# A change to a kernel

A Trainium2 kernel in Tile. Each change is traced through the code before it is run; then its result is given, and at the end why.

## The inputs

From the reference program:

~~~python
D_MODEL = 1024
BATCH = 1
SEQ = 256
DEPTH = 1
D_MIX = D_MODEL
D_A = D_MIX // 2
D_B = D_MIX - D_A
HEAD_CH = 64
N_HEADS_A = D_A // HEAD_CH
N_HEADS_B = D_B // HEAD_CH
CONV_A_WIDTH = 3
CONV_B_WIDTH = 31
D_IN = 3 * D_A + 2 * D_B
N_GROUPS = 4
EXPERTS_PER_GROUP = 8
N_EXPERTS = N_GROUPS * EXPERTS_PER_GROUP
TOP_K_IN_GROUP = 2
D_EXPERT = D_MODEL // 2
EPS = 1e-6
kernel_name = "hybrid_shortconv_conformer_hmoe_encoder"
_drawn_inputs = setup_inputs
def setup_inputs(seed: int = 0) -> dict:
    key = jax.random.key(seed)
    ks = jax.random.split(key, 20)
    f32 = jnp.float32
    nrm = lambda k, shape, scale: jax.random.normal(k, shape, f32) * scale
    L = DEPTH
    return {
        "x": jax.random.normal(ks[0], (BATCH, SEQ, D_MODEL), f32),
        "norm_mix_g": 1.0 + nrm(ks[1], (L, D_MODEL), 0.02),
        "w_in": nrm(ks[2], (L, D_MODEL, D_IN), D_MODEL ** -0.5),
        "conv_a_w": nrm(ks[3], (L, CONV_A_WIDTH, D_A), CONV_A_WIDTH ** -0.5),
        "conv_b_w": nrm(ks[4], (L, CONV_B_WIDTH, D_B), CONV_B_WIDTH ** -0.5),
        "conv_b_bias": nrm(ks[5], (L, D_B), 0.02),
        "ln_b_g": 1.0 + nrm(ks[6], (L, D_B), 0.02),
        "ln_b_b": nrm(ks[7], (L, D_B), 0.02),
        "beta_a": 1.0 + nrm(ks[8], (L, D_A), 0.02),
        "beta_b": 1.0 + nrm(ks[9], (L, D_B), 0.02),
        "w_out": nrm(ks[10], (L, D_MIX, D_MODEL), D_MIX ** -0.5),
        "norm_ffn_g": 1.0 + nrm(ks[11], (L, D_MODEL), 0.02),
        "w_route_group": nrm(ks[12], (L, D_MODEL, N_GROUPS), D_MODEL ** -0.5),
        "b_route_group": nrm(ks[13], (L, N_GROUPS), 0.01),
        "w_route_expert": nrm(ks[14], (L, D_MODEL, N_EXPERTS), D_MODEL ** -0.5),
        "b_route_expert": nrm(ks[15], (L, N_EXPERTS), 0.01),
        "w1": nrm(ks[16], (L, N_EXPERTS, D_MODEL, D_EXPERT), D_MODEL ** -0.5),
        "w3": nrm(ks[17], (L, N_EXPERTS, D_MODEL, D_EXPERT), D_MODEL ** -0.5),
        "w2": nrm(ks[18], (L, N_EXPERTS, D_EXPERT, D_MODEL), D_EXPERT ** -0.5),
        "norm_final_g": 1.0 + nrm(ks[19], (D_MODEL,), 0.02),
    }
def setup_inputs(seed=0):
    import zlib
    import numpy as np
    out = dict(_drawn_inputs(seed))
    spreads = {}
    factors = {'ln_b_g': 3.265,
     'ln_b_b': 3.61,
     'beta_a': 3.465,
     'beta_b': 3.23,
     'norm_ffn_g': 2.863,
     'b_route_group': 8.0,
     'b_route_expert': 4.232,
     'norm_final_g': 2.838}
    for name, (base, spread) in spreads.items():
        noise = np.random.default_rng([zlib.crc32(name.encode()), seed]).standard_normal(out[name].shape)
        drawn = base * np.exp(spread * noise) if base else spread * noise
        out[name] = __import__('jax').numpy.asarray(drawn.astype(out[name].dtype))
    for name, factor in factors.items():
        out[name] = (out[name] * factor).astype(out[name].dtype)
    return out
~~~

## The kernel

This version passes the check below. Lines that stand in the diff are not repeated here, as marked.

~~~python
from contextlib import ExitStack
import concourse.bass as bass
import concourse.tile as tile
from concourse import mybir
from concourse.bass import ds
# ... lines 6 to 11 stand in the diff
AF = mybir.ActivationFunctionType
OP = mybir.AluOpType
AX = mybir.AxisListType
PSUM = bass.MemoryType.PSUM
P = 128
T = 256
D = 1024
KD = D // P
CM = 512
NB = CM // P
E_ALL = 32
GRP = 4
EPG = E_ALL // GRP
F = 512
KF = F // P
CAP = 64
EPS = 1e-6
NEG = -1e30
BIG = 1024.0
RING = 20
WA, WB = 3, 31
HALO = (WB - 1) // 2
@with_exitstack
def encoder_kernel(ctx, tc, x, norm_mix_g, w_in, conv_a_w, conv_b_w, conv_b_bias, ln_b_g, ln_b_b,
                   beta_a, beta_b, w_out, norm_ffn_g, w_route_group, b_route_group,
                   w_route_expert, b_route_expert, w1, w3, w2, norm_final_g, out):
    nc = tc.nc
    PE, V, S, G = nc.tensor, nc.vector, nc.scalar, nc.gpsimd
    ring = ctx.enter_context(tc.tile_pool(name="ring", bufs=RING))
# ... lines 41 to 46 stand in the diff
    COL = {"i": 0, "b": 1, "c": 2, "v": 3, "g": 4}
    for name in "gvcib":
        c0 = COL[name] * CM
# ... lines 50 to 56 stand in the diff
    w2_v = w2[0].rearrange("e (p k) d -> e p k d", k=KF)
    for pr in range(E_ALL // 2):
        for nm, wv, hk in (("w1", w1_v, 4), ("w3", w3_v, 4), ("w2", w2_v, 2)):
            for h in range(2):
# ... lines 61 to 123 stand in the diff
    G.iota(ioe, pattern=[[1, E_ALL]], base=0, channel_multiplier=0, allow_small_or_imprecise_dtypes=True)
    gid = cst.tile([P, GRP, EPG], FT, name="gid")
    G.iota(gid, pattern=[[1, GRP], [0, EPG]], base=0, channel_multiplier=0,
           allow_small_or_imprecise_dtypes=True)
# ... lines 128 to 148 stand in the diff
        for k in range(KD):
            o = pt[k // 2][:, (k % 2) * T + h * P:(k % 2) * T + h * P + P]
            PE.matmul(o, xk[:, k], dg[:, h], start=True, stop=True)
    for k in range(KD):
        o = pt[k // 2][:, (k % 2) * T:(k % 2) * T + T]
        if k % 2:
# ... lines 155 to 357 stand in the diff
    iotab = iota
    def onehot(pr, sc):
        g = wk.tile([P, 2, 2 * CAP], FT, name="gt", bufs=3)
        for h in range(2):
            for e in range(2):
                n = 2 * pr + e
                V.tensor_scalar(g[:, h, e * CAP:(e + 1) * CAP], iotab, pm[:, h, n:n + 1], sc(h, n),
                                op0=OP.is_equal, op1=OP.mult)
        return g
    def gather(pr):
        g = onehot(pr, lambda h, n: r2[:, h:h + 1])
        xg = wk.tile([P, KD, 2 * CAP], FT, name="xg")
        for q in range(2):
            p = ps.tile([P, 4, P], FT, name="gp", tag="mm")
            for k in range(4):
                for h in range(2):
                    xk = x1[:, h].rearrange("p (d k) -> p k d", k=KD)
                    PE.matmul(p[:, k], xk[:, 4 * q + k], g[:, h], start=(h == 0), stop=(h == 1))
            V.tensor_tensor(xg[:, 4 * q:4 * q + 4], p,
                            g2[:, 4 * q:4 * q + 4, None].to_broadcast([P, 4, P]), op=OP.mult)
        return xg
    xgs = {0: gather(0)}
    w12 = cst.tile([P, 2, 2], FT, name="w12")
    pe_ = cst.tile([P, 2, GRP], FT, name="pe_")
    psel = cst.tile([P, 2], FT, name="psel")
    ngm = cst.tile([P, 2], FT, name="ngm")
    nem = cst.tile([P, 2], FT, name="nem")
    V.tensor_scalar(ngm, gm[:, :, 0], -1.0, None, op0=OP.mult)
    V.tensor_scalar(nem, em[:, :, 0], -1.0, None, op0=OP.mult)
    for h in range(2):
        S.activation(pe_[:, h], lg[:, h, 0:GRP], AF.Exp, bias=ngm[:, h:h + 1], accum_out=psel[:, h:h + 1])
        S.activation(w12[:, h], em[:, h, 0:2], AF.Exp, bias=nem[:, h:h + 1])
    wsum = cst.tile([P, 2], FT, name="wsum")
    V.tensor_tensor(wsum, w12[:, :, 0], w12[:, :, 1], op=OP.add)
    V.tensor_tensor(wsum, wsum, psel, op=OP.mult)
# ... lines 393 to 400 stand in the diff
    PE.matmul(cnt, ones_bf, mb[:, 1], start=False, stop=True)
    cmax = cst.tile([P, 1], FT, name="cmax")
    V.tensor_reduce(out=cmax, in_=cnt, axis=AX.X, op=OP.max)
    cint = cst.tile([P, 1], I32, name="cint")
    V.tensor_copy(cint, cmax)
    accm = acc_tiles()
    NP = E_ALL // 2
    def spread(pr):
        g = onehot(pr, lambda h, n: cw[:, h, n:n + 1])
        p = ps.tile([P, 2, P], FT, name="gwp", tag="mm")
        for h in range(2):
            PE.transpose(p[:, h], g[:, h], ident)
        gw = wk.tile([P, 2, P], FT, name="gw")
        S.copy(gw, p)
        return gw
    def hidden(pr):
        xg = xgs.pop(pr)
        hs = []
        for nm in ("w1", "w3"):
            p = ps.tile([P, F], FT, name="ph", tag="h")
            for k in range(KD):
                for e in range(2):
                    w = tiles[nm, 2 * pr + e, k // 4]
                    PE.matmul(p[e * CAP:(e + 1) * CAP], xg[:, k, e * CAP:(e + 1) * CAP], w[:, k % 4],
                              start=(k == 0), stop=(k == KD - 1))
            hs.append(p)
            if nm == "w1":
                sl = wk.tile([P, F], FT, name="sl", bufs=1)
                S.activation(sl, p, AF.Silu)
        a = wk.tile([P, F], FT, name="a")
        V.tensor_tensor(a, hs[1], sl, op=OP.mult)
        return a
    def turn(a):
        p = ps.tile([P, KF, P], FT, name="tp", tag="mm")
        ak = a.rearrange("p (f k) -> p k f", k=KF)
        for k in range(KF):
            PE.transpose(p[:, k], ak[:, k], ident)
        at = wk.tile([P, KF, P], FT, name="at")
        V.tensor_copy(at, p)
        return at
    def down(pr, at):
        ys = []
        for nh in range(2):
            p = ps.tile([P, 512], FT, name="yp", tag="mm")
            for k in range(KF):
                for e in range(2):
                    w = tiles["w2", 2 * pr + e, k // 2]
                    PE.matmul(p[e * CAP:(e + 1) * CAP], at[:, k, e * CAP:(e + 1) * CAP],
                              w[:, k % 2, nh * 512:(nh + 1) * 512], start=(k == 0), stop=(k == KF - 1))
            ysb = wk.tile([P, 512], FT, name="ysb", bufs=3)
            S.copy(ysb, p)
            ys.append(ysb)
        return ys
    def combine(pr, gw, ys):
        for h in range(2):
            for nh in range(2):
                PE.matmul(accm[h][nh], gw[:, h], ys[nh], start=(pr == 0), stop=(pr == NP - 1))
    def general():
        top = nc.values_load(cint[0:1, 0:1], min_val=0, max_val=T)
        with tc.If(top > CAP):
            cr = wk.tile([P, 2, E_ALL], FT, name="cr", bufs=1)
            V.tensor_scalar(cr, pm, float(CAP), None, op0=OP.is_ge)
            V.tensor_tensor(cr, cr, cw, op=OP.mult)
            cr2 = wk.tile([P, 2, E_ALL], FT, name="cr2", bufs=1)
            tT = ring.tile([P, KD, T], FT, name="tT", tag="wt")
            dg2 = wk.tile([P, 2, P], FT, name="dg2", bufs=1)
            for h in range(2):
                V.tensor_scalar(dg2[:, h], ident, r2[:, h:h + 1], None, op0=OP.mult)
                xk = x1[:, h].rearrange("p (d k) -> p k d", k=KD)
                for k in range(KD):
                    p = ps.tile([P, P], FT, name="ftp", tag="mm")
                    PE.matmul(p, xk[:, k], dg2[:, h], start=True, stop=True)
                    V.tensor_scalar(tT[:, k, h * P:(h + 1) * P], p, g2[:, k:k + 1], None, op0=OP.mult)
            with tc.For_i(0, E_ALL) as e:
                def fetch(wv, k, n):
                    ts = []
                    for h in range(2):
                        t = ring.tile([P, 2048], FT, name="ft", tag="wt")
                        tv = t.rearrange("p (a b) -> p a b", b=n)
                        nc.sync.dma_start(out=tv, in_=wv[ds(e, 1)][0][:, h * (k // 2):(h + 1) * (k // 2), :])
                        ts.append(tv)
                    return ts
                f1 = fetch(w1_v, KD, F)
                f3 = fetch(w3_v, KD, F)
                f2 = fetch(w2_v, KF, D)
                for h in range(2):
                    hs = []
                    for f in (f1, f3):
                        p = ps.tile([P, F], FT, name="fh", tag="h")
                        for k in range(KD):
                            PE.matmul(p, tT[:, k, h * P:(h + 1) * P], f[k // 4][:, k % 4],
                                      start=(k == 0), stop=(k == KD - 1))
                        hs.append(p)
                    sl = wk.tile([P, F], FT, name="sl", bufs=1)
                    S.activation(sl, hs[0], AF.Silu)
                    a = wk.tile([P, F], FT, name="a")
                    V.scalar_tensor_tensor(a, hs[1], cr[:, h, 0:1], sl, op0=OP.mult, op1=OP.mult)
                    at = turn(a)
                    for nh in range(2):
                        p = ps.tile([P, 512], FT, name="fy", tag="mm")
                        for k in range(KF):
                            PE.matmul(p, at[:, k], f2[k // 2][:, k % 2, nh * 512:(nh + 1) * 512],
                                      start=(k == 0), stop=(k == KF - 1))
                        sl_ = slice(nh * 512, (nh + 1) * 512)
                        V.tensor_tensor(x1[:, h, sl_], p, x1[:, h, sl_], op=OP.add)
                V.tensor_copy(cr2[:, :, 0:E_ALL - 1], cr[:, :, 1:E_ALL])
                V.tensor_copy(cr[:, :, 0:E_ALL - 1], cr2[:, :, 0:E_ALL - 1])
# ... lines 508 to 516 stand in the diff
            gfb = ring.tile([P, 2048], FT, name="gfb", tag="wt")[:, 0:D]
            for nh in range(2):
# ... lines 519 to 533 stand in the diff
        for nh in range(2):
            sl = slice(nh * 512, (nh + 1) * 512)
            V.tensor_tensor(x1[:, h, sl], accm[h][nh], x1[:, h, sl], op=OP.add)
        jk = wk.tile([P, KD, 2 * CAP], FT, name="xg")
        S.activation(jk.rearrange("p a b -> p (a b)"), x1[:, h], AF.Square, accum_out=ss[:, h:h + 1])
        S.activation(r2[:, h:h + 1], ss[:, h:h + 1], AF.Sqrt, bias=epst, scale=1.0 / D)
        V.reciprocal(r2[:, h:h + 1], r2[:, h:h + 1])
        V.scalar_tensor_tensor(x1[:, h], x1[:, h], r2[:, h:h + 1], gfb, op0=OP.mult, op1=OP.mult)
        nc.sync.dma_start(out=ov[:, h], in_=x1[:, h])
_INS = ["x", "norm_mix_g", "w_in", "conv_a_w", "conv_b_w", "conv_b_bias", "ln_b_g", "ln_b_b",
        "beta_a", "beta_b", "w_out", "norm_ffn_g", "w_route_group", "b_route_group",
        "w_route_expert", "b_route_expert", "w1", "w3", "w2", "norm_final_g"]
_OUTS = [((1, 256, 1024), "float32")]
def kernel(**inputs):
    import numpy as _np
    import concourse.bacc as _bacc
    import concourse.tile as _tile
    from concourse.bass_utils import run_bass_kernel_spmd as _run
    nc = _bacc.Bacc("TRN2", target_bir_lowering=False, num_devices=1)
    arrays, args = {}, []
    for name in _INS:
        a = _np.ascontiguousarray(inputs[name])
        arrays[f"in_{name}_dram"] = a
        args.append(nc.dram_tensor(f"in_{name}_dram", a.shape, mybir.dt.from_np(a.dtype), kind="ExternalInput").ap())
    for i, (shape, dtype) in enumerate(_OUTS):
        dt = mybir.dt.from_np(_np.dtype(dtype))
        args.append(nc.dram_tensor(f"out_{i}_dram", shape, dt, kind="ExternalOutput").ap())
    with _tile.TileContext(nc) as tc:
        encoder_kernel(tc, *args)
    r = _run(nc, [arrays], core_ids=[0])
    got = tuple(r.results[0][f"out_{i}_dram"] for i in range(len(_OUTS)))
    return got[0]
~~~

## The check

Each version is built for the chip and then run in the instruction-level simulator with its race detector on. The run must end, and the outputs must be finite and agree with the reference within bounds. A version can fail by a data race, a semaphore race, a deadlock, NaN or inf, wrong values, a read of memory that it has not written, or a refusal by the build. The simulator fills memory that was never written with NaN and refuses most reads of bytes that still belong to an earlier tile. Tile gives a tile its slot at its first write; tiles of one tag take their slots in the order in which the code first writes them, while other ready work may be reordered; a deadlock over slots is found when the kernel is built.

## Change 1, to the kernel above

~~~diff
--- before.py
+++ after.py
@@ -6,6 +6,7 @@
 from concourse.masks import make_identity
 from concourse._compat import with_exitstack
 FT = mybir.dt.float32
+FR = mybir.dt.float32r
 BF = mybir.dt.bfloat16
 I32 = mybir.dt.int32
 U32 = mybir.dt.uint32
@@ -41,6 +42,9 @@
     cst = ctx.enter_context(tc.tile_pool(name="cst", bufs=1))
     pacc = ctx.enter_context(tc.tile_pool(name="pacc", bufs=1, space=PSUM))
     ps = ctx.enter_context(tc.tile_pool(name="ps", bufs=2, space=PSUM))
+    mixctx = ExitStack()
+    mx = mixctx.enter_context(tc.tile_pool(name="mx", bufs=1))
+    mx2 = mixctx.enter_context(tc.tile_pool(name="mx2", bufs=2))
     ctx.enter_context(tc.manual_schedule())
     stream = []
     w_in_v = w_in[0].rearrange("(p k) c -> p k c", k=KD)
@@ -50,7 +54,7 @@
         for h in range(2):
             stream.append((("in", name, h), w_in_v[:, 4 * h:4 * h + 4, c0:c0 + CM]))
     w_out_v = w_out[0].rearrange("(b p) d -> p b d", p=P)
-    for j in (2, 3, 0, 1):
+    for j in range(4):
         stream.append((("out", j), w_out_v[:, 2 * j:2 * j + 2, :]))
     w1_v = w1[0].rearrange("e (p k) f -> e p k f", k=KD)
     w3_v = w3[0].rearrange("e (p k) f -> e p k f", k=KD)
@@ -61,63 +65,68 @@
                 for e in (2 * pr, 2 * pr + 1):
                     stream.append(((nm, e, h), wv[e][:, hk * h:hk * (h + 1), :]))
     tiles = {}
-    state = {"next": 0}
-    def load(n=1):
-        for _ in range(n):
-            i = state["next"]
-            if i >= len(stream):
-                return
-            key, src = stream[i]
-            t = ring.tile([P, 2048], FT, name="wt", tag="wt")
-            a = src.shape[1]
-            tv = t.rearrange("p (a b) -> p a b", a=a)
+    live = {"n": 0, "next": 0}
+    def slot(dt=FT, name="wt"):
+        live["n"] += 1
+        assert live["n"] <= RING
+        return ring.tile([P, 2048], dt, name=name, tag="wt")
+    def done(n):
+        live["n"] -= n
+    def fill(upto=None):
+        while live["n"] < RING and live["next"] < (len(stream) if upto is None else upto):
+            key, src = stream[live["next"]]
+            tv = slot().rearrange("p (a b) -> p a b", a=src.shape[1])
             nc.sync.dma_start(out=tv, in_=src)
             tiles[key] = tv
-            state["next"] += 1
+            live["next"] += 1
     x1 = cst.tile([P, 2, D], FT, name="x1")
     xv = x[0].rearrange("(h p) d -> p h d", p=P)
     nc.sync.dma_start(out=x1[:, 0], in_=xv[:, 0])
     nc.sync.dma_start(out=x1[:, 1], in_=xv[:, 1])
-    load(RING)
-    mixctx = ExitStack()
-    mx = mixctx.enter_context(tc.tile_pool(name="mx", bufs=1))
-    mx2 = mixctx.enter_context(tc.tile_pool(name="mx2", bufs=2))
+    fill(14)
     NPR = WB + WA + 5
     R_B, R_A, R_BIAS, R_LG, R_LB, R_BA, R_BB = 0, WB, WB + WA, WB + WA + 1, WB + WA + 2, WB + WA + 3, WB + WA + 4
-    prow = mx.tile([NPR, CM], FT, name="prow")
-    S.dma_start(out=prow[0:WB], in_=conv_b_w[0])
-    S.dma_start(out=prow[R_A:R_A + WA], in_=conv_a_w[0])
-    for r, a in ((R_BIAS, conv_b_bias), (R_LG, ln_b_g), (R_LB, ln_b_b), (R_BA, beta_a), (R_BB, beta_b)):
-        S.dma_start(out=prow[r:r + 1], in_=a)
-    g1 = cst.tile([P, KD], FT, name="g1")
-    S.dma_start(out=g1, in_=norm_mix_g.rearrange("o (p k) -> (o p) k", k=KD))
-    g2 = cst.tile([P, KD], FT, name="g2")
-    S.dma_start(out=g2, in_=norm_ffn_g.rearrange("o (p k) -> (o p) k", k=KD))
-    NR = GRP + E_ALL
-    wr = cst.tile([P, KD, NR], FT, name="wr")
-    S.dma_start(out=wr[:, :, 0:GRP], in_=w_route_group[0].rearrange("(p k) r -> p k r", k=KD))
-    S.dma_start(out=wr[:, :, GRP:NR], in_=w_route_expert[0].rearrange("(p k) r -> p k r", k=KD))
-    brow = cst.tile([1, NR], FT, name="brow")
-    S.dma_start(out=brow[:, 0:GRP], in_=b_route_group)
-    S.dma_start(out=brow[:, GRP:NR], in_=b_route_expert)
     ident = cst.tile([P, P], FT, name="ident")
     make_identity(nc, ident)
+    g1 = cst.tile([P, KD], FT, name="g1")
+    G.dma_start(out=g1, in_=norm_mix_g.rearrange("o (p k) -> (o p) k", k=KD))
+    prow = mx.tile([NPR, CM], FT, name="prow", tag="prow")
+    G.dma_start(out=prow[0:WB], in_=conv_b_w[0])
+    for r, a in ((R_BIAS, conv_b_bias), (R_LG, ln_b_g), (R_LB, ln_b_b), (R_BA, beta_a), (R_BB, beta_b)):
+        G.dma_start(out=prow[r:r + 1], in_=a)
+    G.dma_start(out=prow[R_A:R_A + WA], in_=conv_a_w[0])
+    g2 = cst.tile([P, KD], FT, name="g2")
+    G.dma_start(out=g2, in_=norm_ffn_g.rearrange("o (p k) -> (o p) k", k=KD))
+    g2r = mx.tile([KD, P], FT, name="g2r")
+    G.dma_start(out=g2r, in_=norm_ffn_g.rearrange("o (k p) -> (o k) p", k=KD))
+    NR = 8 + E_ALL
+    wr = cst.tile([P, KD, NR], FT, name="wr")
+    V.memset(wr[:, :, GRP:8], 0.0)
+    G.dma_start(out=wr[:, :, 0:GRP], in_=w_route_group[0].rearrange("(k p) r -> p k r", k=KD))
+    G.dma_start(out=wr[:, :, 8:NR], in_=w_route_expert[0].rearrange("(k p) r -> p k r", k=KD))
+    brow = cst.tile([1, NR], FT, name="brow")
+    V.memset(brow[:, GRP:8], NEG)
+    G.dma_start(out=brow[:, 0:GRP], in_=b_route_group)
+    G.dma_start(out=brow[:, 8:NR], in_=b_route_expert)
     epst = cst.tile([P, 1], FT, name="epst")
     V.memset(epst, EPS)
     onesd = cst.tile([P, P], FT, name="onesd")
     V.memset(onesd, 1.0 / CM)
-    headm = cst.tile([P, P], FT, name="headm")
-    V.memset(headm, 0.0)
+    hsel = cst.tile([P, 2], FT, name="hsel")
+    V.memset(hsel, 0.0)
     for a in range(2):
-        V.memset(headm[64 * a:64 * a + 64, 64 * a:64 * a + 64], 1.0 / 64.0)
+        V.memset(hsel[64 * a:64 * a + 64, a:a + 1], 1.0 / 64.0)
     onerow = cst.tile([1, P], FT, name="onerow")
     V.memset(onerow, 1.0)
+    ones_bf = cst.tile([P, P], BF, name="ones_bf")
+    V.memset(ones_bf, 1.0)
+    ub = mx.tile([P, NB, T + 2 * HALO], FT, name="ub", tag="ub")
+    V.memset(ub[:, :, 0:HALO], 0.0)
+    V.memset(ub[:, :, T + HALO:], 0.0)
     tri = cst.tile([P, P], BF, name="tri")
     G.memset(tri, 1.0)
     G.affine_select(out=tri, in_=tri, compare_op=OP.is_gt, fill=0.0, base=0,
                     pattern=[[1, P]], channel_multiplier=-1)
-    ones_bf = cst.tile([P, P], BF, name="ones_bf")
-    V.memset(ones_bf, 1.0)
     iota = cst.tile([P, CAP], FT, name="iota")
     G.iota(iota, pattern=[[1, CAP]], base=0, channel_multiplier=0, allow_small_or_imprecise_dtypes=True)
     ioe = cst.tile([P, E_ALL], FT, name="ioe")
@@ -128,21 +137,18 @@
     def acc_tiles():
         return [[pacc.tile([P, 512], FT, name=f"acc{a}{b}", tag=f"acc{a}{b}") for b in range(2)]
                 for a in range(2)]
+    hT = mx.tile([P, KD, T], FT, name="hT", tag="hT")
+    junk = hT.rearrange("p k t -> p (k t)")
     ss = cst.tile([P, 2], FT, name="ss")
     r1 = cst.tile([P, 2], FT, name="r1")
-    dg = mx.tile([P, 2, P], FT, name="dg")
-    hT = mx.tile([P, KD, T], FT, name="hT", tag="hT")
+    dg = mx2.tile([P, 2, P], FT, name="dg", tag="sg")
+    S.activation(junk[:, 0:D], x1[:, 0], AF.Square, accum_out=ss[:, 0:1])
+    V.scalar_tensor_tensor(junk[:, D:], x1[:, 1], 1.0, x1[:, 1], op0=OP.mult, op1=OP.mult,
+                           accum_out=ss[:, 1:2])
     for h in range(2):
-        S.activation(hT.rearrange("p k t -> p (k t)")[:, h * D:(h + 1) * D], x1[:, h], AF.Square,
-                     accum_out=ss[:, h:h + 1])
         S.activation(r1[:, h:h + 1], ss[:, h:h + 1], AF.Sqrt, bias=epst, scale=1.0 / D)
         V.reciprocal(r1[:, h:h + 1], r1[:, h:h + 1])
         V.tensor_scalar(dg[:, h], ident, r1[:, h:h + 1], None, op0=OP.mult)
-    prm = cst.tile([P, NB, NPR], FT, name="prm")
-    pp = ps.tile([P, NB, NPR], FT, name="pp", tag="mm")
-    for b in range(NB):
-        PE.transpose(pp[:, b, :], prow[:, b * P:(b + 1) * P], ident[:NPR, :NPR])
-    S.copy(prm, pp)
     pt = [t for row in acc_tiles() for t in row]
     for h in range(2):
         xk = x1[:, h].rearrange("p (d k) -> p k d", k=KD)
@@ -155,203 +161,287 @@
             S.mul(hT[:, k], o, g1[:, k:k + 1])
         else:
             V.tensor_scalar(hT[:, k], o, g1[:, k:k + 1], None, op0=OP.mult)
+    prm = cst.tile([P, NB, NPR], FT, name="prm")
+    pp = ps.tile([P, NB, NPR], FT, name="pp", tag="mm")
+    for b in range(NB):
+        PE.transpose(pp[:, b, :], prow[:, b * P:(b + 1) * P], ident[:NPR, :NPR])
+    V.tensor_copy(prm, pp)
+    xhi = slot(FR, "xhi").rearrange("p (k t) -> p k t", k=KD)
+    xlo = slot(FR, "xlo").rearrange("p (k t) -> p k t", k=KD)
+    hi = {}
+    def split_x():
+        S.copy(xhi, hT)
+        G.tensor_tensor(xlo, hT, xhi.bitcast(FT), op=OP.subtract)
+    def split_w(key):
+        w = tiles[key]
+        h_ = slot(FR, "whi").rearrange("p (a b) -> p a b", a=w.shape[1])
+        S.copy(h_, w)
+        hi[key] = h_
+    def split_lo(key, eng):
+        w = tiles[key]
+        eng.tensor_tensor(w.bitcast(FR), w, hi[key].bitcast(FT), op=OP.subtract)
+    NPJ = [0]
+    def pj_tile():
+        NPJ[0] += 1
+        return ps.tile([P, T], FT, name="pj", tag=("h", "mm")[NPJ[0] % 2])
     def proj(name, b):
-        p = ps.tile([P, T], FT, name="pj", tag="h")
+        p = pj_tile()
+        bs = slice(b * P, (b + 1) * P)
+        if ("in", name, 0) not in hi:
+            for k in range(KD):
+                w = tiles["in", name, k // 4]
+                PE.matmul(p, w[:, k % 4, bs], hT[:, k], start=(k == 0), stop=(k == KD - 1))
+            return p
         for k in range(KD):
-            w = tiles["in", name, k // 4]
-            PE.matmul(p, w[:, k % 4, b * P:(b + 1) * P], hT[:, k], start=(k == 0), stop=(k == KD - 1))
+            w = hi["in", name, k // 4][:, k % 4, bs]
+            PE.matmul(p, w, xhi[:, k], start=(k == 0), stop=False)
+            PE.matmul(p, w, xlo[:, k], start=False, stop=False)
+        for k in range(KD):
+            w = tiles["in", name, k // 4].bitcast(FR)[:, k % 4, bs]
+            PE.matmul(p, w, xhi[:, k], start=False, stop=(k == KD - 1))
         return p
-    ub = mx.tile([P, NB, T + 2 * HALO], FT, name="ub")
-    G.memset(ub[:, :, 0:HALO], 0.0)
-    G.memset(ub[:, :, T + HALO:], 0.0)
     y = mx.tile([P, 2 * NB, T], FT, name="y")
     vb = y[:, NB:, :]
+    cacc = [pacc.tile([P, 512], FT, name=f"ca{b}", tag=f"acc0{b}") for b in range(2)]
+    ready = [False] * NB
     def conv_b():
         for b in range(NB):
+            a = cacc[b // 2][:, (b % 2) * T:(b % 2) * T + T]
             w = lambda j: prm[:, b, R_B + j:R_B + j + 1]
             while not ready[b]:
                 yield False
-            V.tensor_scalar(vb[:, b], ub[:, b, 0:T], w(0), prm[:, b, R_BIAS:R_BIAS + 1],
+            V.tensor_scalar(a, ub[:, b, 0:T], w(0), prm[:, b, R_BIAS:R_BIAS + 1],
                             op0=OP.mult, op1=OP.add)
             yield True
             for j in range(1, WB):
-                V.scalar_tensor_tensor(vb[:, b], ub[:, b, j:j + T], w(j), vb[:, b], op0=OP.mult, op1=OP.add)
+                V.scalar_tensor_tensor(vb[:, b] if j == WB - 1 else a, ub[:, b, j:j + T], w(j), a,
+                                       op0=OP.mult, op1=OP.add)
                 yield True
-    ready = [False] * NB
     taps = conv_b()
     def run_taps(n):
         for _ in range(n):
             if next(taps, False) is False:
                 return
-    sgs = {}
-    def gate(b):
+    def gate_val(b):
         p = proj("g", b)
         sg = mx2.tile([P, T], FT, name="sg")
         S.activation(sg, p, AF.Sigmoid)
-        sgs[b] = sg
-    def val(b):
         p = proj("v", b)
-        V.tensor_tensor(ub[:, b, HALO:HALO + T], p, sgs.pop(b), op=OP.mult)
+        V.tensor_tensor(ub[:, b, HALO:HALO + T], p, sg, op=OP.mult)
         ready[b] = True
-    for b2 in range(2):
-        gate(2 * b2)
-        run_taps(12)
-        gate(2 * b2 + 1)
-        run_taps(12)
-        val(2 * b2)
-        run_taps(12)
-        val(2 * b2 + 1)
-        run_taps(10)
-    load(4)
-    def head_stats(blk):
-        sq = mx2.tile([P, T], FT, name="sq")
-        S.activation(sq, y[:, blk], AF.Square)
-        p = ps.tile([P, T], FT, name="hs", tag="mm")
-        PE.matmul(p, headm, sq, start=True, stop=True)
-        return p
-    def head_scale(blk, p, row):
-        rt = mx2.tile([P, T], FT, name="rt")
-        S.activation(rt, p, AF.Sqrt, bias=epst)
-        V.reciprocal(rt, rt)
-        b = blk % NB
-        V.scalar_tensor_tensor(y[:, blk], y[:, blk], prm[:, b, row:row + 1], rt, op0=OP.mult, op1=OP.mult)
-    def a_block(b):
-        p = proj("c", b)
-        ca = mx2.tile([P, T], FT, name="ca", tag="sg")
-        S.copy(ca, p)
-        run_taps(8)
+    gate_val(0)
+    run_taps(17)
+    split_x()
+    gate_val(1)
+    run_taps(17)
+    split_w(("in", "c", 0))
+    split_lo(("in", "c", 0), G)
+    split_w(("in", "c", 1))
+    split_lo(("in", "c", 1), G)
+    gate_val(2)
+    run_taps(17)
+    gate_val(3)
+    done(4)
+    run_taps(200)
+    ca = mx.tile([P, NB, T], FT, name="ca", tag="hT")
+    def tmp():
+        return mx2.tile([P, T], FT, name="tmp", bufs=3)
+    def a_mid(b):
         p = proj("i", b)
+        ai = tmp()
+        S.copy(ai, p)
         ua = mx2.tile([P, T + 2], FT, name="ua")
         G.memset(ua[:, 0:1], 0.0)
         G.memset(ua[:, T + 1:], 0.0)
-        V.tensor_tensor(ua[:, 1:T + 1], p, ca, op=OP.mult)
-        w = lambda j: prm[:, b, R_A + j:R_A + j + 1]
-        V.tensor_scalar(y[:, b], ua[:, 0:T], w(0), None, op0=OP.mult)
-        for j in (1, 2):
-            V.scalar_tensor_tensor(y[:, b], ua[:, j:j + T], w(j), y[:, b], op0=OP.mult, op1=OP.add)
-        run_taps(8)
+        G.tensor_tensor(ua[:, 1:T + 1], ai, ca[:, b], op=OP.mult)
+        ts = []
+        for j in range(WA):
+            t = y[:, b] if j == 0 else tmp()
+            S.mul(t, ua[:, j:j + T], prm[:, b, R_A + j:R_A + j + 1])
+            if j:
+                G.tensor_tensor(y[:, b], y[:, b], t, op=OP.add)
+    def a_out(b):
         p = proj("b", b)
-        V.tensor_tensor(y[:, b], p, y[:, b], op=OP.mult)
-        run_taps(8)
-    def ln_b():
-        mu = ps.tile([P, T], FT, name="mu", tag="mm")
-        for b in range(NB):
-            PE.matmul(mu, onesd, vb[:, b], start=(b == 0), stop=(b == NB - 1))
-        for b in range(NB):
-            V.tensor_tensor(vb[:, b], vb[:, b], mu, op=OP.subtract)
-        va = ps.tile([P, T], FT, name="va", tag="mm")
+        t = tmp()
+        S.copy(t, p)
+        G.tensor_tensor(y[:, b], y[:, b], t, op=OP.mult)
+    split_w(("in", "i", 0))
+    split_lo(("in", "i", 0), G)
+    split_w(("in", "i", 1))
+    split_lo(("in", "i", 1), G)
+    fill()
+    for b in range(NB):
+        p = proj("c", b)
+        S.copy(ca[:, b], p)
+    done(4)
+    split_w(("in", "b", 0))
+    split_lo(("in", "b", 0), G)
+    split_w(("in", "b", 1))
+    split_lo(("in", "b", 1), G)
+    fill()
+    for b in range(NB):
+        a_mid(b)
+    done(4)
+    for j in range(2):
+        split_w(("out", j))
+        split_lo(("out", j), G)
+    fill()
+    for b in range(NB):
+        a_out(b)
+    done(6)
+    for j in range(2, 4):
+        split_w(("out", j))
+        split_lo(("out", j), G)
+    def head_stats(g0, eng):
+        p = ps.tile([P, 2, 8], FT, name="hs", tag="mm")
         for b in range(NB):
             sq = mx2.tile([P, T], FT, name="sq")
-            S.activation(sq, vb[:, b], AF.Square)
-            PE.matmul(va, onesd, sq, start=(b == 0), stop=(b == NB - 1))
-        rt = mx2.tile([P, T], FT, name="rt")
-        S.activation(rt, va, AF.Sqrt, bias=epst)
-        V.reciprocal(rt, rt)
-        for b in range(NB):
-            V.tensor_tensor(vb[:, b], vb[:, b], rt, op=OP.mult)
-            S.activation(vb[:, b], vb[:, b], AF.Silu, bias=prm[:, b, R_LB:R_LB + 1],
-                         scale=prm[:, b, R_LG:R_LG + 1])
-    a_block(0)
-    a_block(1)
-    a_block(2)
-    while next(taps, False):
-        pass
-    pc = proj("c", 3)
-    ca3 = mx2.tile([P, T], FT, name="ca", tag="sg")
-    S.copy(ca3, pc)
-    ln_b()
-    pi = proj("i", 3)
-    ua = mx2.tile([P, T + 2], FT, name="ua")
-    G.memset(ua[:, 0:1], 0.0)
-    G.memset(ua[:, T + 1:], 0.0)
-    V.tensor_tensor(ua[:, 1:T + 1], pi, ca3, op=OP.mult)
-    w = lambda j: prm[:, 3, R_A + j:R_A + j + 1]
-    V.tensor_scalar(y[:, 3], ua[:, 0:T], w(0), None, op0=OP.mult)
-    for j in (1, 2):
-        V.scalar_tensor_tensor(y[:, 3], ua[:, j:j + T], w(j), y[:, 3], op0=OP.mult, op1=OP.add)
-    pb = proj("b", 3)
-    V.tensor_tensor(y[:, 3], pb, y[:, 3], op=OP.mult)
-    load(6)
-    for blk in (4, 5, 6, 7, 0, 1, 2, 3):
-        head_scale(blk, head_stats(blk), R_BB if blk >= NB else R_BA)
+            S.activation(sq, y[:, g0 + b], AF.Square)
+            for h in range(2):
+                PE.matmul(p[:, h, 2 * b:2 * b + 2], sq[:, h * P:(h + 1) * P], hsel, start=True, stop=True)
+        rs = mx2.tile([P, 2, 8], FT, name="rs")
+        S.activation(rs, p, AF.Sqrt, bias=epst)
+        V.reciprocal(rs, rs)
+        rx = mx.tile([P, 2, 8, 64], FT, name="rx", tag="ub")
+        eng.tensor_copy(rx, rs[:, :, :, None].to_broadcast([P, 2, 8, 64]))
+        return rx
+    yhi = slot(FR, "yhi").rearrange("p (b t) -> p b t", b=2 * NB)
+    fill()
+    def head_scale(g0, rs, row):
+        for b2 in range(2):
+            p = ps.tile([P, 2, T], FT, name="hb", tag="h")
+            for b in range(2):
+                for h in range(2):
+                    c = 2 * (2 * b2 + b)
+                    PE.transpose(p[:, b, h * P:(h + 1) * P],
+                                 rs[:, h, c:c + 2].rearrange("p a b -> p (a b)"), ident)
+            for b in range(2):
+                n = 2 * b2 + b
+                yb = y[:, g0 + n]
+                V.scalar_tensor_tensor(yb, yb, prm[:, n, row:row + 1], p[:, b], op0=OP.mult, op1=OP.mult)
+                S.copy(yhi[:, g0 + n], yb)
+                V.tensor_tensor(yb.bitcast(FR), yb, yhi[:, g0 + n].bitcast(FT), op=OP.subtract)
     accs = acc_tiles()
-    first, last = (4, 5, 6, 7), (0, 1, 2, 3)
     def oproj(blk, h, nh, st, sp):
-        w = tiles["out", blk // 2]
-        PE.matmul(accs[h][nh], y[:, blk, h * P:(h + 1) * P], w[:, blk % 2, nh * 512:(nh + 1) * 512],
-                  start=st, stop=sp)
-    for blk in first:
+        o = accs[h][nh]
+        ts_ = slice(h * P, (h + 1) * P)
+        cs = slice(nh * 512, (nh + 1) * 512)
+        wh = hi["out", blk // 2][:, blk % 2, cs]
+        wl = tiles["out", blk // 2].bitcast(FR)[:, blk % 2, cs]
+        PE.matmul(o, yhi[:, blk, ts_], wh, start=st, stop=False)
+        PE.matmul(o, yhi[:, blk, ts_], wl, start=False, stop=False)
+        PE.matmul(o, y[:, blk, ts_].bitcast(FR), wh, start=False, stop=sp)
+    def oproj_a(blk):
         for h in range(2):
             for nh in range(2):
-                oproj(blk, h, nh, blk == first[0], False)
-    V.tensor_tensor(wr, wr, g2[:, :, None].to_broadcast([P, KD, NR]), op=OP.mult)
+                oproj(blk, h, nh, blk == 0, False)
+    mu = ps.tile([P, T], FT, name="mu", tag="mm")
+    for b in range(NB):
+        PE.matmul(mu, onesd, vb[:, b], start=(b == 0), stop=(b == NB - 1))
+    V.tensor_tensor(vb, vb, mu[:, None, :].to_broadcast([P, NB, T]), op=OP.subtract)
+    rsa = head_stats(0, G)
+    va = ps.tile([P, 2], FT, name="va", tag="mm")
+    sqs = ca
+    for b in range(NB):
+        S.activation(sqs[:, b], vb[:, b], AF.Square)
+    for h in range(2):
+        for b in range(NB):
+            PE.matmul(va[:, h:h + 1], sqs[:, b, h * P:(h + 1) * P], onesd[:, 0:1], start=(b == 0), stop=(b == NB - 1))
+    rv = mx2.tile([P, 2], FT, name="rv")
+    S.activation(rv, va, AF.Sqrt, bias=epst)
+    V.reciprocal(rv, rv)
+    prv = ps.tile([P, T], FT, name="prv", tag="mm")
+    for h in range(2):
+        PE.transpose(prv[:, h * P:(h + 1) * P], rv[:, h:h + 1].to_broadcast([P, P]), ident)
+    for b in range(NB):
+        V.tensor_tensor(vb[:, b], vb[:, b], prv, op=OP.mult)
+        S.activation(vb[:, b], vb[:, b], AF.Silu, bias=prm[:, b, R_LB:R_LB + 1],
+                     scale=prm[:, b, R_LG:R_LG + 1])
+    head_scale(0, rsa, R_BA)
+    oproj_a(0)
+    oproj_a(1)
+    rsb = head_stats(NB, V)
+    oproj_a(2)
+    oproj_a(3)
+    done(4)
+    head_scale(NB, rsb, R_BB)
+    fill()
+    pg = ps.tile([P, KD], FT, name="pg", tag="mm")
+    PE.transpose(pg, g2r, ident[:KD, :KD])
+    V.tensor_tensor(wr, wr, pg[:, :, None].to_broadcast([P, KD, NR]), op=OP.mult)
     bb = cst.tile([P, NR], FT, name="bb")
     pbb = ps.tile([P, NR], FT, name="pbb", tag="mm")
     PE.matmul(pbb, onerow, brow, start=True, stop=True)
     S.copy(bb, pbb)
     r2 = cst.tile([P, 2], FT, name="r2")
+    s4 = cst.tile([P, 2, 2], FT, name="s4")
     xT = mx.tile([P, KD, T], FT, name="xT", tag="hT")
     lg = cst.tile([P, 2, NR], FT, name="lg")
-    for h in range(2):
-        for blk in last:
-            for nh in range(2):
-                oproj(blk, h, nh, False, blk == last[-1])
-        for nh in range(2):
-            sl = slice(nh * 512, (nh + 1) * 512)
-            V.tensor_tensor(x1[:, h, sl], accs[h][nh], x1[:, h, sl], op=OP.add)
-        S.activation(ub.rearrange("p b t -> p (b t)")[:, 0:D], x1[:, h], AF.Square, accum_out=ss[:, h:h + 1])
+    def residual(h, nh):
+        sl = slice(nh * 512, (nh + 1) * 512)
+        V.tensor_tensor(x1[:, h, sl], accs[h][nh], x1[:, h, sl], op=OP.add)
+        jk = mx.tile([P, 512], FT, name="jk1", tag="prow")
+        S.activation(jk, x1[:, h, sl], AF.Square,
+                     accum_out=s4[:, h, nh:nh + 1])
+    def logits(h, nh):
+        p = ps.tile([P, 4, P], FT, name="xtp", tag="h")
+        for k in range(4):
+            PE.transpose(p[:, k], x1[:, h, (4 * nh + k) * P:(4 * nh + k + 1) * P], ident)
+        hs = slice(h * P, (h + 1) * P)
+        V.tensor_copy(xT[:, 4 * nh:4 * nh + 4, hs], p)
+        if nh == 0:
+            pls[h] = ps.tile([P, NR], FT, name="pl", tag="mm")
+        for k in range(4 * nh, 4 * nh + 4):
+            PE.matmul(pls[h], xT[:, k, hs], wr[:, k], start=(k == 0), stop=(k == KD - 1))
+    def finish(h):
+        V.tensor_tensor(ss[:, h:h + 1], s4[:, h, 0:1], s4[:, h, 1:2], op=OP.add)
         S.activation(r2[:, h:h + 1], ss[:, h:h + 1], AF.Sqrt, bias=epst, scale=1.0 / D)
         V.reciprocal(r2[:, h:h + 1], r2[:, h:h + 1])
-    load(4)
-    for h in range(2):
-        xk = x1[:, h].rearrange("p (d k) -> p k d", k=KD)
-        for q in range(2):
-            p = ps.tile([P, 4, P], FT, name="xtp", tag="h")
-            for k in range(4):
-                PE.transpose(p[:, k], xk[:, 4 * q + k], ident)
-            if q:
-                S.copy(xT[:, 4 * q:4 * q + 4, h * P:(h + 1) * P], p)
-            else:
-                V.tensor_copy(xT[:, 4 * q:4 * q + 4, h * P:(h + 1) * P], p)
-        pl = ps.tile([P, NR], FT, name="pl", tag="mm")
-        for k in range(KD):
-            PE.matmul(pl, xT[:, k, h * P:(h + 1) * P], wr[:, k], start=(k == 0), stop=(k == KD - 1))
-        V.scalar_tensor_tensor(lg[:, h], pl, r2[:, h:h + 1], bb, op0=OP.mult, op1=OP.add)
-    gl = cst.tile([P, 2, 8], FT, name="gl")
-    V.memset(gl, NEG)
-    V.tensor_copy(gl[:, :, 0:GRP], lg[:, :, 0:GRP])
+        V.scalar_tensor_tensor(lg[:, h], pls[h], r2[:, h:h + 1], bb, op0=OP.mult, op1=OP.add)
+    pls = {}
+    for h, nh in ((0, 0), (0, 1), (1, 0), (1, 1)):
+        for blk in range(NB, 2 * NB):
+            oproj(blk, h, nh, False, blk == 2 * NB - 1)
+        residual(h, nh)
+        if (h, nh) == (0, 1):
+            logits(0, 0)
+        if (h, nh) == (1, 0):
+            logits(0, 1)
+            finish(0)
+        if (h, nh) == (1, 1):
+            logits(1, 0)
+    done(5)
+    logits(1, 1)
+    finish(1)
+    fill()
     gm = cst.tile([P, 2, 8], FT, name="gm")
     gi = cst.tile([P, 2, 8], U32, name="gi")
-    for h in range(2):
-        V.max(gm[:, h], gl[:, h])
-        V.max_index(gi[:, h], gm[:, h], gl[:, h])
     gf = cst.tile([P, 2], FT, name="gf")
-    V.tensor_copy(gf, gi[:, :, 0])
     le = cst.tile([P, 2, E_ALL], FT, name="le")
     gidf = gid.rearrange("p a b -> p (a b)")
-    for h in range(2):
-        V.tensor_scalar(le[:, h], gidf, gf[:, h:h + 1], NEG, op0=OP.not_equal, op1=OP.mult)
-    V.tensor_tensor(le, le, lg[:, :, GRP:NR], op=OP.add)
     em = cst.tile([P, 2, 8], FT, name="em")
     ei = cst.tile([P, 2, 8], U32, name="ei")
+    ef = cst.tile([P, 2, 2], FT, name="ef")
+    m1 = cst.tile([P, 2, E_ALL], FT, name="m1")
+    m2 = cst.tile([P, 2, E_ALL], FT, name="m2")
+    mb = cst.tile([P, 2, E_ALL], BF, name="mb")
+    pm = cst.tile([P, 2, E_ALL], FT, name="pm")
     for h in range(2):
+        V.max(gm[:, h], lg[:, h, 0:8])
+        V.max_index(gi[:, h], gm[:, h], lg[:, h, 0:8])
+        V.tensor_copy(gf[:, h:h + 1], gi[:, h, 0:1])
+        V.tensor_scalar(le[:, h], gidf, gf[:, h:h + 1], NEG, op0=OP.not_equal, op1=OP.mult)
+        V.tensor_tensor(le[:, h], le[:, h], lg[:, h, 8:NR], op=OP.add)
         V.max(em[:, h], le[:, h])
         V.max_index(ei[:, h], em[:, h], le[:, h])
-    ef = cst.tile([P, 2, 2], FT, name="ef")
-    V.tensor_copy(ef, ei[:, :, 0:2])
-    m1 = cst.tile([P, 2, E_ALL], FT, name="m1")
-    m2 = cst.tile([P, 2, E_ALL], FT, name="m2")
-    ioeb = ioe[:, None, :].to_broadcast([P, 2, E_ALL])
-    V.tensor_tensor(m1, ioeb, ef[:, :, 0:1].to_broadcast([P, 2, E_ALL]), op=OP.is_equal)
-    V.tensor_tensor(m2, ioeb, ef[:, :, 1:2].to_broadcast([P, 2, E_ALL]), op=OP.is_equal)
-    mb = cst.tile([P, 2, E_ALL], BF, name="mb")
-    V.tensor_tensor(mb, m1, m2, op=OP.add)
+        V.tensor_copy(ef[:, h], ei[:, h, 0:2])
+        V.tensor_scalar(m1[:, h], ioe, ef[:, h, 0:1], None, op0=OP.is_equal)
+        V.scalar_tensor_tensor(mb[:, h], ioe, ef[:, h, 1:2], m1[:, h], op0=OP.is_equal, op1=OP.add)
+        V.tensor_scalar(pm[:, h], mb[:, h], -BIG, BIG, op0=OP.mult, op1=OP.add)
     pos = ps.tile([P, 2, E_ALL], FT, name="pos", tag="mm")
     PE.matmul(pos[:, 0], tri, mb[:, 0], start=True, stop=True)
     PE.matmul(pos[:, 1], ones_bf, mb[:, 0], start=True, stop=False)
     PE.matmul(pos[:, 1], tri, mb[:, 1], start=False, stop=True)
-    pm = cst.tile([P, 2, E_ALL], FT, name="pm")
-    V.tensor_scalar(pm, mb, -BIG, BIG, op0=OP.mult, op1=OP.add)
     V.tensor_tensor(pm, pos, pm, op=OP.add)
     mixctx.close()
     wk = ctx.enter_context(tc.tile_pool(name="wk", bufs=2))
@@ -393,8 +483,9 @@
     V.reciprocal(wsum, wsum)
     cw = cst.tile([P, 2, E_ALL], FT, name="cw")
     V.tensor_tensor(w12, w12, wsum[:, :, None].to_broadcast([P, 2, 2]), op=OP.mult)
+    V.tensor_tensor(m2, mb, m1, op=OP.subtract)
+    V.tensor_tensor(m2, m2, w12[:, :, 1:2].to_broadcast([P, 2, E_ALL]), op=OP.mult)
     V.tensor_tensor(m1, m1, w12[:, :, 0:1].to_broadcast([P, 2, E_ALL]), op=OP.mult)
-    V.tensor_tensor(m2, m2, w12[:, :, 1:2].to_broadcast([P, 2, E_ALL]), op=OP.mult)
     V.tensor_tensor(cw, m1, m2, op=OP.add)
     cnt = ps.tile([P, E_ALL], FT, name="cnt", tag="mm")
     PE.matmul(cnt, ones_bf, mb[:, 0], start=True, stop=False)
@@ -508,9 +599,16 @@
     prev = None
     for pr in range(NP):
         a = hidden(pr)
-        load(8)
+        done(8)
+        fill()
+        if prev is not None:
+            combine(*prev)
+        gw = spread(pr)
+        at = turn(a)
         if pr + 1 < NP:
             xgs[pr + 1] = gather(pr + 1)
+        if pr == NP - 2:
+            general()
         if pr == NP - 1:
             gfrow = ring.tile([P, 2048], FT, name="gfrow", tag="wt")[0:1, 0:D]
             S.dma_start(out=gfrow, in_=norm_final_g.rearrange("(o d) -> o d", o=1))
@@ -519,15 +617,10 @@
                 p = ps.tile([P, 512], FT, name="gfp", tag="mm")
                 PE.matmul(p, onerow, gfrow[:, nh * 512:(nh + 1) * 512], start=True, stop=True)
                 S.copy(gfb[:, nh * 512:(nh + 1) * 512], p)
-        gw = spread(pr)
-        at = turn(a)
-        if prev is not None:
-            combine(*prev)
         ys = down(pr, at)
-        load(4)
+        done(4)
+        fill()
         prev = (pr, gw, ys)
-        if pr == NP - 2:
-            general()
     combine(*prev)
     ov = out[0].rearrange("(h p) d -> p h d", p=P)
     for h in range(2):
~~~

### Trace

1. Hunks in order.
- `FR` float32r is added.
- The `mx`/`mx2` pools open earlier.
- The `out` stream order becomes 0..3.
- `load` becomes `slot`/`done`/`fill`, a Python count over tag `wt`.
- Parameter DMAs move to `G`; `wr`/`brow` are padded to 40 columns; `hsel` and `g2r` are new.
- `dg` takes tag `sg`; `prm` moves later.
- Projections use hi/lo float32r splits in `wt` slots.
- `conv_b` accumulates in PSUM tags `acc00`/`acc01`.
- Head statistics, LayerNorm, output projection and router are rewritten on tags `mm`, `h`, `ub`, `hT`, `prow`.
- `m2` is computed as `mb - m1`.
- In the pair loop, `combine`, `spread` and `turn` move up, and `general()` moves ahead of `down(pr, at)`.

2. Pools. Ring: 20 × 8192 = 163840 B. The `cst` tiles: `x1` 8192, `wr` 1280, `prm` 624, four 512 B tiles or fewer each for `ident`, `onesd`, `onerow` (1536 together), bf16 and index tiles 1024, router and small tiles the rest, about 15188 in all. `mx`: `prow` 2048, `g2r` 512, `ub` 4576, `hT` 8192, `y` 8192 = 23520. `mx2`: `sg` 2048, `tmp` 3072, `ua` 2064, `sq` 2048, `rs` 128, `rv` 16 = 9376. The sum is 211924 against about 212,800 B, leaving about 900 B. Rounding small tiles to 32 B costs some hundreds of bytes, so the sum fits narrowly. After `mixctx.close()`, `wk` takes about 31 KiB, less than the mix pools held.

3. Do the splits read written bytes? `S.copy(h_, w)` writes the high part; then `eng.tensor_tensor(w.bitcast(FR), w, hi[key].bitcast(FT), op=OP.subtract)` overwrites the weight with its residue. `proj` reads `hi` and the residue only if the key is in `hi`. For `g` and `v` no key exists, so they use plain `hT`. The operands of each split matmul are float32r on both sides. `G` touches only SBUF in `split_lo`, `a_mid` (`ai` copied by `S`) and `a_out` (`t` copied by `S`), which respects the Trainium skill's PSUM page: GpSimd cannot access PSUM. Closed.

4. Does an aliased tag trap a tile? `ca` takes tag `hT`; the last reads of `hT` are `split_x` and `gate_val(3)`, both earlier in the code. `xT` takes it after the `sqs` reads. The first `rx` takes `ub` after `run_taps(200)`: 4 × 31 = 124 steps, of which 51 at most were consumed before, so all taps finish. The second `rx` follows `head_scale(0, rsa, R_BA)`, which reads the first. `cacc` is dead before `accs`. `jk1` reuses `prow`, last read by the transposes into `pp`. These orders close.

5. PSUM groups. In the convolution PSUM tile two 256-column halves are engine-written with no matmul open there. In `va`, column `h` finishes its four-matmul group before the next begins, so a second `start` harms no unfinished sum. `pls[0]` is read by `finish(0)` before `logits(1, 0)`. In `oproj`, each `accs[h][nh]` has its own bank, starting at `blk == 0` with `st` only on the first of the three products. Closed.

6. Router. `lg[:, h, 0:8]` has NEG in columns 4..7: `wr` is zero there and `brow` NEG. Experts start at 8 in `wr`, `brow` and `le`. Chunking `(k p)` matches contiguous 128-column transposes and `g2r`. `m2 = mb - m1` gives the second one-hot before `m1` is scaled. Consistent.

7. Ring count through the mix phase. `fill(14)` gives 14; `xhi`, `xlo` 16; the `c` splits 18; `done(4)` 14; the `i` splits 16; `fill` 20. `done(4)` 16, `b` splits 18, fill 20. `done(4)` 16, two `out` splits 18, fill 20. `done(6)` 14 (two `b`, two highs, `xhi`, `xlo`), two more splits 16, `yhi` 17, fill 20. `done(4)` 16, fill 20. `done(5)` 15, fill 20. Each decrement matches tiles whose reads precede it, and all 20 held are expert tiles: 12 of pair 0 and 8 of pair 1.

8. Pair loop. pr = 0: `hidden` ends the use of 8, and `fill` adds 8; `down` ends 4, and `fill` adds 4. Every pair thus starts with 20: its own 12 and the next pair's first 8. pr = 7 repeats this. pr = 14: 12 of pair 14 and 8 of pair 15. After `hidden(14)`, `done(8)` leaves 12 and `fill()` adds only the last 4 (`w2` of pair 15), so 16 are held: 4 `w2` tiles of pair 14 and 12 of pair 15.

9. What does `general()` need at its new place? `if pr == NP - 2: general()` now precedes `ys = down(pr, at)`. It allocates from tag `wt` directly, outside `live`: `tT` first, then in the loop `fetch(w1_v, ...)` 2, `fetch(w3_v, ...)` 2, `fetch(w2_v, ...)` 2. That is 7 together, because `f1`, `f3` and `f2` are all fetched before the `for h in range(2)` compute that reads them.

10. Can the held 16 free any slot in time? Pair 14's `w2` tiles are read by `down(14, at)`, after `general()` in code. Pair 15's tiles are read at pr = 15. So 4 slots serve 7 tiles: `tT` 17, `f1` 18 and 19, first of `f3` 20. The second `f3` tile has no slot. `f1` and `tT` release only after the matmuls of the body, and the body's second half needs `f3` and `f2`, whose first writes wait for that release. In the old place, after `down(14)`, 12 were held and 12 + 7 = 19 fit in 20; that arithmetic is gone.

11. Does the untaken branch help? `tc.If(top > CAP)` is decided at run time, but slots are given at build. Language rules make the If a discrete unit, so `down(14)` cannot be interleaved into it to release its four; `tc.manual_schedule()` stands as well. The assert in `slot` does not see these tiles, since `general()` calls `ring.tile`.

12. Weighing. The closest other risk is the narrow space sum, which fits. The slot cycle does not depend on timing or data: 16 held and 7 required of 20. The forecast is a deadlock over `wt` slots, found when the kernel is built, at the second `fetch(w3_v, KD, F)` tile in `general()`.

Verdict before the run: it deadlocks (chance of passing: 4 in 100).

### Result

The version deadlocked.

~~~text
DeadlockException: Deadlock detected!
Tile tT_3196 (needed by I-3191, BassTileConditionalBlock from kernel.py::551) is waiting for a slot of tag 'wt' of pool 'ring' (bufs=20); only 16 of that tag's slots are held (by wt_2991, wt_2993, wt_2995, wt_2997, wt_2999, wt_3001, wt_3003, wt_3005, wt_3076, wt_3078, wt_3080, wt_3082, wt_3122, wt_3124, wt_3126, wt_3128), but this control-flow block can't start until as many are free as its body uses.
If the tiles on a line above must be live at the same time, raise bufs= for their tag or give some of them another tag.
  line 654, in kernel: with _tile.TileContext(nc) as tc:
~~~

## Trying a fix

Steps 9 to 11 found this fault. The 16 `wt` tiles listed are step 10's held tiles, and `tT_3196` opens the seven that the block needs from 20 slots. A repair must put `general()` after `down(14)` again, where only 12 stay held.

~~~diff
--- before.py
+++ after.py
@@ -608,6 +608,4 @@
         if pr + 1 < NP:
             xgs[pr + 1] = gather(pr + 1)
-        if pr == NP - 2:
-            general()
         if pr == NP - 1:
             gfrow = ring.tile([P, 2048], FT, name="gfrow", tag="wt")[0:1, 0:D]
@@ -622,4 +620,6 @@
         fill()
         prev = (pr, gw, ys)
+        if pr == NP - 2:
+            general()
     combine(*prev)
     ov = out[0].rearrange("(h p) d -> p h d", p=P)
~~~

After `down(14, at)` the four `w2` tiles of pair 14 have had their last reads, so 12 tiles stay held and 12 + 7 = 19 fits in 20. `gather(15)` still reads `x1` before the block changes it. In `wk`, `ysb` holds two of three slots across the block, as before the change. The risk is a later fault that the deadlock hid, such as a rounding refusal or precision loss in the float32r splits; passing remains likely. Chance of passing: 84 in 100.

The patched version was refused by the build.

~~~text
DOES NOT COMPILE: [INTERNAL_ERROR] [NCC_INLA001] Unhandled exception with message: === BIR verification failed ===
Reason: Instruction output is consumed by FP32r matmult I-457 but is not rounded to FP32r
Instruction: I-87
Opcode: DMACopy
Instruction Source: (DMACopy: I-87)Source Kernel "kernel:"File "kernel.py",line 79
Output index: 0
Argument AP:
Access Pattern: [[2048,128],[512,4],[1,512]]
Offset: 0
Memory Location: {wt_86}@SB<0,147584>(128x8192)#Internal DebugInfo: <wt_86||[128, 2048]>
[cut]
~~~

### A second try, on top of the first

The deadlock is gone; a build refusal that it hid now shows, in a message that is cut at its end. FP32r matmult I-457 consumes `wt_86`, and DMACopy I-87 writes that location without rounding to FP32r. In `split_lo` the residue goes back in place through `w.bitcast(FR)`, so one tile has a plain float32 load and a float32r matmul reader; the verifier evidently does not credit the later overwrite. Change 1 set this off. `y` has the same slip: float32 results, then `yb.bitcast(FR)`, read by `oproj`. A repair that keeps the residues as float32r operands needs them in tiles that receive only FR writes. Each weight residue takes its own `wt` slot, after which the loaded tile is dead, so `done(1)` evens the count. `ylo` joins `yhi`, and `done(5)` becomes `done(6)`.

~~~diff
--- before.py
+++ after.py
@@ -180,5 +180,8 @@
     def split_lo(key, eng):
         w = tiles[key]
-        eng.tensor_tensor(w.bitcast(FR), w, hi[key].bitcast(FT), op=OP.subtract)
+        l_ = slot(FR, "wlo").rearrange("p (a b) -> p a b", a=w.shape[1])
+        eng.tensor_tensor(l_, w, hi[key].bitcast(FT), op=OP.subtract)
+        tiles[key] = l_
+        done(1)
     NPJ = [0]
     def pj_tile():
@@ -198,5 +201,5 @@
             PE.matmul(p, w, xlo[:, k], start=False, stop=False)
         for k in range(KD):
-            w = tiles["in", name, k // 4].bitcast(FR)[:, k % 4, bs]
+            w = tiles["in", name, k // 4][:, k % 4, bs]
             PE.matmul(p, w, xhi[:, k], start=False, stop=(k == KD - 1))
         return p
@@ -307,4 +310,5 @@
         return rx
     yhi = slot(FR, "yhi").rearrange("p (b t) -> p b t", b=2 * NB)
+    ylo = slot(FR, "ylo").rearrange("p (b t) -> p b t", b=2 * NB)
     fill()
     def head_scale(g0, rs, row):
@@ -321,5 +325,5 @@
                 V.scalar_tensor_tensor(yb, yb, prm[:, n, row:row + 1], p[:, b], op0=OP.mult, op1=OP.mult)
                 S.copy(yhi[:, g0 + n], yb)
-                V.tensor_tensor(yb.bitcast(FR), yb, yhi[:, g0 + n].bitcast(FT), op=OP.subtract)
+                V.tensor_tensor(ylo[:, g0 + n], yb, yhi[:, g0 + n].bitcast(FT), op=OP.subtract)
     accs = acc_tiles()
     def oproj(blk, h, nh, st, sp):
@@ -328,8 +332,8 @@
         cs = slice(nh * 512, (nh + 1) * 512)
         wh = hi["out", blk // 2][:, blk % 2, cs]
-        wl = tiles["out", blk // 2].bitcast(FR)[:, blk % 2, cs]
+        wl = tiles["out", blk // 2][:, blk % 2, cs]
         PE.matmul(o, yhi[:, blk, ts_], wh, start=st, stop=False)
         PE.matmul(o, yhi[:, blk, ts_], wl, start=False, stop=False)
-        PE.matmul(o, y[:, blk, ts_].bitcast(FR), wh, start=False, stop=sp)
+        PE.matmul(o, ylo[:, blk, ts_], wh, start=False, stop=sp)
     def oproj_a(blk):
         for h in range(2):
@@ -411,5 +415,5 @@
         if (h, nh) == (1, 1):
             logits(1, 0)
-    done(5)
+    done(6)
     logits(1, 1)
     finish(1)
~~~

Every float32r matmul operand then lies in a tile written only as FR. A split briefly holds one slot more: at most 19 for `c`, `i`, `b` and the first two `out` tiles. With `yhi` and `ylo` the count is 18 before the fill, and `done(6)` leaves 14, refilled to 20 expert tiles, so the pair loop is unchanged. No pool grows. The remaining risk is another verifier rule, or a value bound reached by the split products. Chance of passing: 80 in 100.

The patched version passed the check.

The run confirms that the order of `general()` and the separate residue tiles together satisfy the check; no run tested the second try's hunks one by one, and the patched version was not run on a chip. "A repair must put `general()` after `down(14)` again" is too strong: at pr = 14, withholding the first `fill()` until `general()` has passed also gives 12 + 7 = 19 on tag `wt`, though no run tried it; `at` of pair 14 would then hold one of its tag's two slots across the block, whose body uses two, so that tag would also need a third slot. The patch cures both faults for the check. It gives up the block's earlier place and one prefetched tile at the `fill()` after `yhi`.

## Why change 1 failed

The rule that decides the deadlock is in its message: this control-flow block can't start until as many `wt` slots are free as its body uses. The slot counts come from the code. Before the change, `general()` stood after `down(pr, at)`, and that order protected it.

The second fault has its own rule, given by the refusal: what a float32r matmul consumes must be produced rounded to FP32r. An in-place rewrite through `bitcast(FR)` left the original unrounded load as a producer of the same tile, and the build did not accept that. That it judges a tile by all of its writers is inferred from the instruction it names. Before the change no operand was float32r, so the rule had nothing to test. The patched version computes the same residues by the same subtractions and stores them in tiles that only FR writes fill.

On a chip. The build stops while the instructions are being ordered, so no program exists and nothing reaches a chip.

The trace in hindsight. Steps 8, 9 and 11 and the shortage in step 10, "So 4 slots serve 7 tiles", decided the first result.

Step 10 is false in "`tT` 17, `f1` 18 and 19, first of `f3` 20": none gets a slot, since `tT` itself waits and the block has not started. Step 12 repeats it in "at the second `fetch(w3_v, KD, F)` tile".

Step 3 closed too early. It noted that the subtraction "overwrites the weight with its residue" and checked the operand types of the matmuls, but not who else writes those tiles. The first try's run showed that the unrounded load in the same tile is refused. Step 12's "The closest other risk is the narrow space sum" therefore missed the second fault.

Step 2's "four 512 B tiles" is wrong: the three tiles it names make the 1536. Step 6 is false in "Experts start at 8 in `wr`, `brow` and `le`": `le` has only `E_ALL` columns and starts at 0, and it is `lg` that is read from column 8. Step 8's "Every pair thus starts with 20" does not hold for pair 15, which starts with its own 12. None of these three slips touches the count at pr = 14.

To carry over. When a block under `tc.If` that takes slots of a shared tag is moved across the last readers of held tiles, count the slots held at its new place and add all that its body uses, untaken branch included. A Python counter such as `live["n"]` misses tiles that the body takes by calling `ring.tile` directly.

When a tile feeds a float32r matmul, look at every writer of that tile, not only the last: a plain float32 load or result in it can be refused even where a later `bitcast(FR)` write covers it.
